# Interleaving the layer-0 memory-attention steps with the tiles of the index-query and query up-projection chunks on TensorE, ScalarE and VectorE

A Trainium2 kernel in raw Bass, reviewed for correctness before it was run.

## The reference

~~~python
import jax, jax.numpy as jnp
from jax import lax
import numpy as np
D_MODEL = 2048
BATCH = 1
SEQ = 256
DEPTH = 2
N_MIXERS = 2
HEAD_DIM = 128
N_ATTN_HEADS = 12
ATTN_WIDTH = N_ATTN_HEADS * HEAD_DIM
Q_LORA = 512
KV_LORA = 256
IDX_HEADS = 16
IDX_DIM = 64
TOPK_MAX = 256
Q_BLOCK = 128
POOL_WINDOWS = (2, 4, 8, 16)
N_POOL_GROUPS = len(POOL_WINDOWS)
POOL_WIDTH = 1536
POOL_GROUP = POOL_WIDTH // N_POOL_GROUPS
N_MEM = 256
N_MEM_HEADS = 4
MEM_WIDTH = N_MEM_HEADS * HEAD_DIM
MIX_WIDTH = ATTN_WIDTH + MEM_WIDTH
D_FF = -(-8 * D_MODEL // (3 * 256)) * 256
ATTN_SPLITS = (Q_LORA, KV_LORA, IDX_DIM, IDX_HEADS, MEM_WIDTH)
ATTN_IN = sum(ATTN_SPLITS)
POOL_IN = POOL_WIDTH + MEM_WIDTH
N_ATTN_LAYERS = (DEPTH + 1) // 2
N_POOL_LAYERS = DEPTH // 2
EPS = 1e-6
kernel_name = "dsa_pool_hybrid_trunk"
def rmsnorm(x, g):
    xf = x.astype(jnp.float32)
    y = xf * lax.rsqrt(jnp.mean(xf * xf, axis=-1, keepdims=True) + EPS)
    return (y * g.astype(jnp.float32)).astype(x.dtype)
def layernorm(x, g, b):
    xf = x.astype(jnp.float32)
    mu = jnp.mean(xf, axis=-1, keepdims=True)
    var = jnp.mean(jnp.square(xf - mu), axis=-1, keepdims=True)
    y = (xf - mu) * lax.rsqrt(var + EPS)
    return (y * g.astype(jnp.float32) + b.astype(jnp.float32)).astype(x.dtype)
def split_cols(a, sizes):
    offs = np.cumsum(sizes)[:-1].tolist()
    return jnp.split(a, offs, axis=-1)
def dsa_mixer(h, w_in, q_norm, kv_norm, w_uq, w_uk, w_uv, w_idx_uq, idx_k_norm, idx_k_bias):
    B, T, _ = h.shape
    c_q, c_kv, k_idx, w_idx, q_mem = split_cols(h @ w_in, ATTN_SPLITS)
    c_q = rmsnorm(c_q, q_norm)
    c_kv = rmsnorm(c_kv, kv_norm)
    k_idx = layernorm(k_idx, idx_k_norm, idx_k_bias)
    q = (c_q @ w_uq).reshape(B, T, N_ATTN_HEADS, HEAD_DIM)
    q_abs = jnp.einsum('bthd,hcd->bthc', q, w_uk)
    q_idx = (c_q @ w_idx_uq).reshape(B, T, IDX_HEADS, IDX_DIM)
    w_idx = w_idx * (IDX_HEADS ** -0.5 * IDX_DIM ** -0.5)
    k_top = min(TOPK_MAX, T // 4)
    n_blk = T // Q_BLOCK
    key_pos = jnp.arange(T)
    scale = HEAD_DIM ** -0.5
    def block(i):
        t0 = i * Q_BLOCK
        qi = lax.dynamic_slice_in_dim(q_idx, t0, Q_BLOCK, 1)
        wi = lax.dynamic_slice_in_dim(w_idx, t0, Q_BLOCK, 1)
        qa = lax.dynamic_slice_in_dim(q_abs, t0, Q_BLOCK, 1)
        qpos = t0 + jnp.arange(Q_BLOCK)
        s = jax.nn.relu(jnp.einsum('bqhd,bsd->bqhs', qi, k_idx))
        score = jnp.einsum('bqh,bqhs->bqs', wi, s).astype(jnp.float32)
        causal = key_pos[None, :] <= qpos[:, None]
        score = jnp.where(causal[None], score, -jnp.inf)
        _, sel = lax.top_k(score, k_top)
        valid = sel <= qpos[None, :, None]
        c_sel = jax.vmap(lambda c, ix: c[ix])(c_kv, sel)
        logits = jnp.einsum('bqhc,bqkc->bqhk', qa, c_sel).astype(jnp.float32) * scale
        logits = jnp.where(valid[:, :, None, :], logits, -jnp.inf)
        p = jax.nn.softmax(logits, axis=-1).astype(c_sel.dtype)
        return jnp.einsum('bqhk,bqkc->bqhc', p, c_sel)
    o_lat = lax.map(block, jnp.arange(n_blk))
    o_lat = o_lat.transpose(1, 0, 2, 3, 4).reshape(B, T, N_ATTN_HEADS, KV_LORA)
    o = jnp.einsum('bthc,hcd->bthd', o_lat, w_uv).reshape(B, T, ATTN_WIDTH)
    return o, q_mem
def pool_mixer(h, w_in, w_group, scale):
    B, T, _ = h.shape
    proj = h @ w_in
    u, q_mem = proj[..., :POOL_WIDTH], proj[..., POOL_WIDTH:]
    uf = u.astype(jnp.float32)
    cs = jnp.concatenate([jnp.zeros((B, 1, POOL_WIDTH), jnp.float32), jnp.cumsum(uf, axis=1)], axis=1)
    pos = jnp.arange(T)
    outs = []
    for g, w in enumerate(POOL_WINDOWS):
        sl = slice(g * POOL_GROUP, (g + 1) * POOL_GROUP)
        seg = cs[..., sl]
        start = jnp.maximum(pos + 1 - w, 0)
        total = jnp.take(seg, pos + 1, axis=1) - jnp.take(seg, start, axis=1)
        cnt = (pos + 1 - start).astype(jnp.float32)
        outs.append(total / cnt[None, :, None] - uf[..., sl])
    y = jnp.stack(outs, axis=2).astype(u.dtype)
    y = jnp.einsum('btgc,gcd->btgd', y, w_group).reshape(B, T, POOL_WIDTH) * scale
    return y, q_mem
def mem_attend(q_mem, mem_k, mem_v):
    B, T = q_mem.shape[:2]
    logits = jnp.einsum('bthd,bnhd->bhtn', q_mem, mem_k).astype(jnp.float32) * HEAD_DIM ** -0.5
    p = jax.nn.softmax(logits, axis=-1).astype(mem_v.dtype)
    return jnp.einsum('bhtn,bnhd->bthd', p, mem_v).reshape(B, T, MEM_WIDTH)
def setup_inputs(seed: int = 0) -> dict:
    key = jax.random.key(seed)
    ks = iter(jax.random.split(key, 32))
    def nrm(shape, fan_in):
        return jax.random.normal(next(ks), shape, jnp.float32) * fan_in ** -0.5
    def gain(shape):
        return 1.0 + 0.1 * jax.random.normal(next(ks), shape, jnp.float32)
    return {
        "x": jax.random.normal(next(ks), (BATCH, SEQ, D_MODEL), jnp.float32),
        "mem": jax.random.normal(next(ks), (BATCH, N_MEM, D_MODEL), jnp.float32),
        "mixer_norm": gain((DEPTH, D_MODEL)),
        "ffn_norm": gain((DEPTH, D_MODEL)),
        "final_norm": gain((D_MODEL,)),
        "mem_norm": gain((D_MODEL,)),
        "w_mem_kv": nrm((DEPTH, D_MODEL, 2 * MEM_WIDTH), D_MODEL),
        "w_out": nrm((DEPTH, MIX_WIDTH, D_MODEL), MIX_WIDTH),
        "w_gate": nrm((DEPTH, D_MODEL, D_FF), D_MODEL),
        "w_up": nrm((DEPTH, D_MODEL, D_FF), D_MODEL),
        "w_down": nrm((DEPTH, D_FF, D_MODEL), D_FF),
        "w_in_attn": nrm((N_ATTN_LAYERS, D_MODEL, ATTN_IN), D_MODEL),
        "q_norm": gain((N_ATTN_LAYERS, Q_LORA)),
        "kv_norm": gain((N_ATTN_LAYERS, KV_LORA)),
        "w_uq": nrm((N_ATTN_LAYERS, Q_LORA, ATTN_WIDTH), Q_LORA),
        "w_uk": nrm((N_ATTN_LAYERS, N_ATTN_HEADS, KV_LORA, HEAD_DIM), HEAD_DIM),
        "w_uv": nrm((N_ATTN_LAYERS, N_ATTN_HEADS, KV_LORA, HEAD_DIM), KV_LORA),
        "w_idx_uq": nrm((N_ATTN_LAYERS, Q_LORA, IDX_HEADS * IDX_DIM), Q_LORA),
        "idx_k_norm": gain((N_ATTN_LAYERS, IDX_DIM)),
        "idx_k_bias": 0.02 * jax.random.normal(next(ks), (N_ATTN_LAYERS, IDX_DIM), jnp.float32),
        "w_in_pool": nrm((N_POOL_LAYERS, D_MODEL, POOL_IN), D_MODEL),
        "w_pool_group": nrm((N_POOL_LAYERS, N_POOL_GROUPS, POOL_GROUP, POOL_GROUP), POOL_GROUP),
        "pool_scale": gain((N_POOL_LAYERS, POOL_WIDTH)),
    }
def reference(x, mem, mixer_norm, ffn_norm, final_norm, mem_norm, w_mem_kv, w_out, w_gate, w_up, w_down,
              w_in_attn, q_norm, kv_norm, w_uq, w_uk, w_uv, w_idx_uq, idx_k_norm, idx_k_bias,
              w_in_pool, w_pool_group, pool_scale):
    B, T, _ = x.shape
    mem_n = rmsnorm(mem, mem_norm)
    for i in range(DEPTH):
        h = rmsnorm(x, mixer_norm[i])
        j = i // N_MIXERS
        if i % N_MIXERS == 0:
            y, q_mem = dsa_mixer(h, w_in_attn[j], q_norm[j], kv_norm[j], w_uq[j], w_uk[j], w_uv[j],
                                 w_idx_uq[j], idx_k_norm[j], idx_k_bias[j])
        else:
            y, q_mem = pool_mixer(h, w_in_pool[j], w_pool_group[j], pool_scale[j])
        kv = mem_n @ w_mem_kv[i]
        mk = kv[..., :MEM_WIDTH].reshape(B, N_MEM, N_MEM_HEADS, HEAD_DIM)
        mv = kv[..., MEM_WIDTH:].reshape(B, N_MEM, N_MEM_HEADS, HEAD_DIM)
        m = mem_attend(q_mem.reshape(B, T, N_MEM_HEADS, HEAD_DIM), mk, mv)
        x = x + jnp.concatenate([y, m], axis=-1) @ w_out[i]
        h = rmsnorm(x, ffn_norm[i])
        x = x + (jax.nn.silu(h @ w_gate[i]) * (h @ w_up[i])) @ w_down[i]
    return rmsnorm(x, final_norm)
_drawn_inputs = setup_inputs
def setup_inputs(seed=0):
    import zlib
    import numpy as np
    out = dict(_drawn_inputs(seed))
    spreads = {}
    factors = {'mem_norm': 5.353, 'idx_k_bias': 3.301}
    for name, (base, spread) in spreads.items():
        noise = np.random.default_rng([zlib.crc32(name.encode()), seed]).standard_normal(out[name].shape)
        drawn = base * np.exp(spread * noise) if base else spread * noise
        out[name] = __import__('jax').numpy.asarray(drawn.astype(out[name].dtype))
    for name, factor in factors.items():
        out[name] = (out[name] * factor).astype(out[name].dtype)
    return out
~~~

## The kernel before

This version passed the check below.

Parts that the change does not touch are left out, as marked.

~~~python
from contextlib import ExitStack
import concourse.bass as bass
from concourse import mybir
F32 = mybir.dt.float32
F32R = mybir.dt.float32r
ACT = mybir.ActivationFunctionType
ALU = mybir.AluOpType
AX = mybir.AxisListType
P = 128
NW = 512
RING = 4
AHEAD = 3
NBANK = 4
EPS = 1e-6
LAG_P, LAG_O = 2, 3
SLOTS = LAG_P + 1
KEYS_LEAD = 2
MASKED = -1.0e30
NONCAUSAL = -1.0e38
TAKEN = -3.0e38
TAKEN_BELOW = -2.0e38
def trunk(nc, x, mem, mixer_norm, ffn_norm, final_norm, mem_norm, w_mem_kv, w_out, w_gate, w_up, w_down,
          w_in_attn, q_norm, kv_norm, w_uq, w_uk, w_uv, w_idx_uq, idx_k_norm, idx_k_bias,
          w_in_pool, w_pool_group, pool_scale, out):
    _, T, D = x.shape
    TT = T // P
    KD = D // P
    DFF = w_gate.shape[2]
    KF = DFF // P
    LAYERS = w_out.shape[0]
    NH, KVL, HD = w_uk.shape[1:]
    QL = q_norm.shape[1]
    KQ, KC = QL // P, KVL // P
    ID = idx_k_norm.shape[1]
    IH = w_idx_uq.shape[2] // ID
    MW = w_mem_kv.shape[2] // 2
    MH = MW // HD
    PW = pool_scale.shape[1]
    NG, PG = w_pool_group.shape[1], w_pool_group.shape[2]
    KG = PG // P
    TOPK = min(256, T // 4)
    ATTN_IN = w_in_attn.shape[2]
    C_KV, C_KI, C_WI, C_QM = QL, QL + KVL, QL + KVL + ID, QL + KVL + ID + IH
    SCALE = HD ** -0.5
    assert TT == 2 and HD == P and MW == NW and QL == NW and 2 * ID == P and T == 2 * P and LAYERS == 2
    assert C_QM + MW == ATTN_IN
    FFN_IT = DFF // NW
    CT_D, CT_F, CT_Q = KD // 2, KF // 2, KQ // 2
    KPC = NW // P
    TILE, CHUNK = {}, {}
    LAST = []
# ... lines 52 to 59 left out
    TILES = tiles
    X_CHUNKS = {"out0": 0, "down0": 4, "out1": 8, "down1": 12}
    HEADS = {"mem0": [(False, h) for h in range(MH)], "self0": [(True, h) for h in range(NH)],
             "mem1": [(False, h) for h in range(MH)]}
    HEADS_BEFORE = {"mem0": 0, "self0": MH, "mem1": MH + NH}
    JOB, TR = {}, {}
    def add(name, count, split=False, first=0):
        for n in range(first, first + count):
            if split:
                TR[name, n] = len(TR)
            JOB[name, n] = len(JOB)
    def keys_before(s):
        return [hp for hp in range(NH // 2) if max(0, 2 * hp - KEYS_LEAD) == s]
    def add_step(group, s):
        for what, lag in (("logits", 0), ("probs", LAG_P), ("output", LAG_O)):
            if 0 <= s - lag < len(HEADS[group]):
                add(f"{what}_{group}", 1, what == "output", s - lag)
    add("memT", KD, True)
    add("mk0", MH)
    add("h0", KD, True)
    add("mk1", MH)
    add("cq", KQ, True)
    add("ckv", KC)
    add("kidx", 1)
    add("qmem0", MH)
    MEM_STEPS = MH + LAG_O
    add_step("mem0", 0)
    add("qidx0", KPC)
    add_step("mem0", 1)
    add_step("mem0", 2)
    add("qidx1", KPC)
    add_step("mem0", 3)
    add("q0", KPC)
    for s in range(4, MEM_STEPS):
        add_step("mem0", s)
    add("score", IH)
    add("q1", KPC)
    add("q2", KPC)
    add("v", TT * NH // 4)
    for s in range(NH + LAG_O):
        for hp in keys_before(s):
            add("k", 1, first=hp)
        add_step("self0", s)
    add("f0", KD, True)
    add("hid0", KPC * FFN_IT, True)
    add("h1", KD, True)
    add("qmem1", MH)
    for s in range(MEM_STEPS):
        add_step("mem1", s)
    add("pool", 2 * KPC)
    add("group", 2 * KG, True)
    add("pool", KPC, first=2 * KPC)
    add("group", 2 * KG, True, first=2 * KG)
    add("f1", KD, True)
    add("hid1", KPC * FFN_IT, True)
    def kt_of(is_self, h):
        return h if is_self else NH + h
    def spans(is_self):
        return ((0, P), (P, P + T)) if is_self else ((0, T), (T, 2 * T))
    SPAN = P + T
    IN1_ORDER = [3, 0, 1, 2]
    with ExitStack() as ctx:
        def sb(name, shape, dt=F32):
            return ctx.enter_context(nc.sbuf_tensor(name, shape, dt))
        def sem(name):
            return ctx.enter_context(nc.semaphore(name))
# ... lines 126 to 133 left out
        GROWS = dict(mix=0, ffn=LAYERS * KD, q=2 * LAYERS * KD)
# ... lines 135 to 138 left out
        NGR = GROWS["kb"] + 1
# ... lines 140 to 154 left out
        def gcol(name, k):
            return gain[:, GROWS[name] + k:GROWS[name] + k + 1]
        def place(off, name, shape, dt=F32):
            with ExitStack() as s:
                if off:
                    s.enter_context(nc.sbuf_tensor(f"pad_{name}", [P, off // 4], F32))
                return s.enter_context(nc.sbuf_tensor(name, shape, dt))
        KB = 1024
        H = 0
# ... lines 164 to 170 left out
        M = H + 32 * KB
# ... lines 172 to 178 left out
        lg = place(m, "lg", [P, SLOTS, TT * T])
        cq_hi = place(m, "cq_hi", [P, KQ, T], F32R)
        cq_lo = place(m + 4 * KB, "cq_lo", [P, KQ, T], F32R)
        qmemT = place(m + 8 * KB, "qmemT", [P, MH, T])
        m += 12 * KB
# ... lines 184 to 203 left out
        psum = ctx.enter_context(nc.psum_tensor("psum", [P, 4 + NBANK, NW], F32))
# ... lines 205 to 244 left out
        FFN_NORM = (F0, F1)
        GAIN_LOADS = 9
        def fp(ap):
            return ap.bitcast(F32)
        def wait_chunk(eng, c):
            eng.wait_ge(tile_used, LAST[c] + 1)
# ... lines 251 to 257 left out
        def bank_of(name, n=0):
            return bank[JOB[name, n] % NBANK]
        def emptied_by(name, n=0):
            return emptied[JOB[name, n] % NBANK]
        def first(c):
            return LAST[c - 1] + 1 if c else 0
        def chunk_width(c):
            return C_QM - QL if c == CHUNK["in0"] + 1 else NW
        def tile_width(t):
            c = CHUNK["in0"] + 1
            return C_QM - QL if first(c) <= t <= LAST[c] else NW
        LG = {"mem0": lg_mem, "self0": lg, "mem1": lg}
        PT = {"mem0": pT_mem, "self0": stage, "mem1": stage}
# ... lines 271 to 319 left out
        def _(pool):
# ... lines 321 to 364 left out
            pool.wait_ge(scored, TT * IH)
            for qb, (a, b) in enumerate(spans(True)):
                pool.affine_select(out=work[:, a:b], in_=acc[:, a:b], compare_op=ALU.is_ge, fill=NONCAUSAL,
                                   base=qb * P, pattern=[[-1, b - a]], channel_multiplier=1).then_inc(causal, 1)
            for qb, (a, b) in enumerate(spans(True)):
                pool.wait_ge(mask_raw, qb + 1)
                pool.affine_select(out=maskb[:, a:b], in_=maskb[:, a:b], compare_op=ALU.is_ge, fill=MASKED,
# ... lines 372 to 400 left out
        def _(act):
# ... lines 402 to 408 left out
            def convert_until(end):
                while nxt[0] < min(end, TILES):
                    convert(nxt[0])
                    nxt[0] += 1
            def convert_for(c, n):
                convert_until(first(c) + n + AHEAD)
            def hi_of(name, n, dst, scale):
                wait_job(act, name, n)
                act.activation(dst, bank_of(name, n)[:, 0:T], ACT.Copy, scale=scale).then_inc(tr_hi, 1)
            def squares(src, junk, norm, part):
                for tt in range(TT):
                    ins = act.activation(junk(tt), src(tt), ACT.Square, accum_out=ssq[:, norm, tt, part])
                return ins
            def take(c, dst, c0, norm=None):
                w = chunk_width(c)
# ... lines 424 to 430 left out
            def pair(c, tt, a, b):
                return psum[:, 2 * (c % 2) + tt, a:b]
            act.dma_start(grow_mem[:, :], rows(mem_norm)).then_inc(gain_mem_in, 16)
            act.wait_ge(gains_ready, 1)
# ... lines 435 to 438 left out
            for q in range(4):
                convert_until(2 * AHEAD + 1 + q)
                ins = squares(lambda tt: memt[:, tt, q * NW:(q + 1) * NW], lambda tt: memt[:, tt, q * NW:(q + 1) * NW], MEM, slice(q, q + 1))
            ins.then_inc(ssq_ready, 1)
            c = CHUNK["mem0"]
# ... lines 444 to 446 left out
            for q in range(4):
                convert_for(c + 1, q + 1)
                act.wait_ge(x_in[q], 16)
                ins = squares(lambda tt: xres[:, tt, q * NW:(q + 1) * NW], lambda tt: memt[:, tt, q * NW:(q + 1) * NW], X0, slice(q, q + 1))
            ins.then_inc(ssq_ready, 1)
            act.wait_ge(gains_ready, 2)
            def first_input(k0):
                for k in range(k0, k0 + KPC):
                    hi_of("h0", k, h_hi[:, k, :], gcol("mix", k))
            convert_for(c + 1, 6)
            first_input(0)
            convert_until(LAST[c + 1] + 1 + AHEAD)
            take(c + 1, mv0, 0, MEM)
            c = CHUNK["mem1"]
            convert_for(c, 3)
            first_input(4)
            convert_for(c, 5)
            first_input(8)
            convert_until(LAST[c] + 1 + AHEAD)
            wait_job(act, "mk0", MH - 1)
            take(c, stage, 0, MEM)
            convert_for(c + 1, 3)
            first_input(12)
            convert_until(LAST[c + 1] + 1 + AHEAD)
# ... lines 471 to 481 left out
            c += 1
            convert_for(c, 6)
            for k in range(KQ):
                hi_of("cq", k, cq_hi[:, k, :], gcol("q", k))
            convert_until(LAST[c] + 1 + AHEAD)
            wait_chunk(act, c)
# ... lines 488 to 499 left out
            c += 1
            convert_for(c, 5)
            wait_job(act, "kidx")
            act.activation(kidxT[:, :], bank_of("kidx")[:, 0:T], ACT.Identity, scale=gcol("ki", 0),
                           bias=gcol("kb", 0)).then_inc(emptied_by("kidx"), 1)
            convert_until(LAST[c] + 1 + AHEAD)
            take(c, proj, C_QM, X0)
            def attend(group, s):
                order, lg, pT = HEADS[group], LG[group], PT[group]
                if 0 <= s - LAG_P < len(order):
                    n = s - LAG_P
                    width = spans(order[n][0])[-1][1]
                    wait_job(act, f"probs_{group}", n)
                    if n >= 2:
                        wait_job(act, f"output_{group}", n - 2)
                    act.activation(pT[:, n % 2, 0:width], bank_of(f"probs_{group}", n)[:, 0:width],
                                   ACT.Copy).then_inc(emptied_by(f"probs_{group}", n), 1)
                if 0 <= s - LAG_O:
                    n = s - LAG_O
                    hi_of(f"output_{group}", n, mix_hi[:, kt_of(*order[n]), :], 1.0)
                if s < len(order):
                    slot = s % SLOTS
                    act.wait_ge(lg_ready, HEADS_BEFORE[group] + s + 1)
                    for qb, (a, b) in enumerate(spans(order[s][0])):
                        ins = act.activation(lg[:, slot, a:b], lg[:, slot, a:b], ACT.Exp, bias=lmax[:, slot, qb:qb + 1],
                                             accum_out=lsum[:, slot, qb:qb + 1])
                    ins.then_inc(exp_done, 1)
            c = CHUNK["idx"]
            convert_until(LAST[c] + 1 + AHEAD)
            act.wait_ge(ssq_ready, KIDX + 1)
            take(c, stage, 0)
            convert_until(LAST[c + 1] + 1 + AHEAD)
            take(c + 1, proj, 0)
            attend("mem0", 0)
            attend("mem0", 1)
            c = CHUNK["uq"]
            convert_until(LAST[c] + 1 + AHEAD)
            wait_job(act, "qidx0", KPC - 1)
            take(c, stage, 0)
            attend("mem0", 2)
            convert_until(LAST[c + 1] + 1 + AHEAD)
            wait_job(act, "qidx1", KPC - 1)
            take(c + 1, proj, 0)
            attend("mem0", 3)
            attend("mem0", 4)
            convert_until(LAST[c + 2] + 1 + AHEAD)
            wait_job(act, "q0", KPC - 1)
            take(c + 2, stage, 0)
            attend("mem0", 5)
            attend("mem0", 6)
            for h in range(IH):
                wait_job(act, "score", h)
                if h >= 2:
                    act.wait_ge(scored, TT * (h - 1))
                act.activation(relus[:, h % 2, :], bank_of("score", h)[:, 0:SPAN], ACT.Relu).then_inc(emptied_by("score", h), 1)
            for n in range(2):
                for k in range(KPC):
                    wait_job(act, f"q{n + 1}", k)
                    act.activation(qT[:, (n + 1) * KPC + k, :], bank_of(f"q{n + 1}", k)[:, 0:T],
                                   ACT.Copy).then_inc(emptied_by(f"q{n + 1}", k), 1)
            for j in range(TT * NH // 4):
                wait_job(act, "v", j)
                st, hc = j % TT, j // TT
                act.activation(v[:, st, hc * NW:(hc + 1) * NW], bank_of("v", j), ACT.Copy).then_inc(emptied_by("v", j), 1)
            for s in range(NH):
                for hp in keys_before(s):
                    wait_job(act, "k", hp)
                    act.activation(kT[:, 2 * hp:2 * hp + 2, :], bank_of("k", hp).rearrange("p (h s) -> p h s", h=2),
                                   ACT.Copy).then_inc(emptied_by("k", hp), 1)
                attend("self0", s)
            def residual(name, per, norm, next_input=None):
                c0 = CHUNK[name]
                for n in range(D // NW):
                    convert_until(LAST[c0 + n] + 1 + AHEAD)
                    if next_input:
                        for k in range(KPC * n, KPC * (n + 1)):
                            hi_of(next_input[0], k, h_hi[:, k, :], gcol(next_input[1], next_input[2] + k))
                    act.wait_ge(x_new, X_CHUNKS[name] + n + 1)
                    squares(lambda tt: xres[:, tt, n * NW:(n + 1) * NW], lambda tt: pair(c0 + n, tt, 0, NW), norm,
                            slice(n, n + 1)).then_inc(taken[n % 2], 1)
            def ffn(layer):
# ... lines 581 to 602 left out
            for n in range(LAG_O):
                convert_for(c, n + 1)
                attend("self0", NH + n)
            residual("out0", CT_D, F0, ("f0", "ffn", 0))
# ... lines 607 to 616 left out
            take_in1(1)
            for s in range(MEM_STEPS):
                convert_for(c + 2, s + 1)
                attend("mem1", s)
            take_in1(2)
            convert_for(c + 3, 5)
            group(0)
            convert_for(c + 3, 6)
            group(1)
            take_in1(3)
            for g in (2, 3):
                convert_for(c + 4, g)
                group(g)
            residual("out1", CT_D, F1, ("f1", "ffn", KD))
# ... lines 631 to 638 left out
        def _(dve):
            seq = [0]
            def did(ins):
                seq[0] += 1
                ins.then_inc(dve_seq, 1)
                return seq[0]
            def convert(t, more=0):
                s, w = t % RING, tile_width(t)
# ... lines 647 to 649 left out
            def convert_until(end):
                while nxt[0] < min(end, TILES):
                    convert(nxt[0])
                    nxt[0] += 1
            def convert_for(c, n):
                convert_until(first(c) + n + AHEAD)
            def lo_of(name, n, dst, hi, scale):
# ... lines 657 to 675 left out
            def mem_keys(l, dst):
                convert_for(CHUNK[f"mem{l}"] + 1, 4)
                for h in range(MH):
                    copy_of(f"mk{l}", h, dst[:, h, :])
            c = CHUNK["mem0"]
            mem_keys(0, mk0T)
            convert_for(c + 1, 6)
            first_input(0)
            c = CHUNK["mem1"]
            convert_for(c, 3)
            first_input(4)
            convert_for(c, 5)
            first_input(8)
            convert_for(c + 1, 3)
            first_input(12)
            mem_keys(1, mk1T)
# ... lines 692 to 697 left out
            c += 1
            convert_for(c, 6)
            for k in range(KQ):
                lo_of("cq", k, cq_lo[:, k, :], cq_hi[:, k, :], gcol("q", k))
            convert_until(LAST[c] + 1 + AHEAD)
            wait_taken(dve, c)
# ... lines 704 to 711 left out
            c += 1
            convert_for(c, 3)
            dve.wait_ge(rstd_ready, KIDX + 1)
            for tt in range(TT):
                dve.tensor_scalar(kdup[:, tt, 1, :], kdup[:, tt, 0, :], rstd[:, KIDX, tt:tt + 1], None, ALU.mult).then_inc(kv_normed, 1)
                dve.tensor_scalar(kdup[:, tt, 0, :], kdup[:, tt, 0, :], rstd[:, KIDX, tt:tt + 1], None, ALU.mult).then_inc(kv_normed, 1)
            convert_for(c, 5)
            for k in range(KC):
                wait_job(dve, "ckv", k)
                dve.tensor_scalar(ckvT[:, k, :], bank_of("ckv", k)[:, 0:T], gcol("kv", k), None, ALU.mult).then_inc(emptied_by("ckv", k), 1)
            def attend(group, s):
                order, lg = HEADS[group], LG[group]
                if s < len(order):
                    is_self, h = order[s]
                    slot, both = s % SLOTS, spans(is_self)
                    width = both[-1][1]
                    if is_self and h == 0:
                        dve.wait_ge(causal, 2 * TT)
                    wait_job(dve, f"logits_{group}", s)
                    if s >= SLOTS:
                        wait_job(dve, f"probs_{group}", s - SLOTS)
                    src, dst = bank_of(f"logits_{group}", s)[:, 0:width], lg[:, slot, 0:width]
                    if is_self:
                        ins = dve.scalar_tensor_tensor(out=dst, in0=src, scalar=SCALE, in1=maskb[:, :], op0=ALU.mult, op1=ALU.add)
                    else:
                        ins = dve.tensor_scalar(dst, src, SCALE, None, ALU.mult)
                    ins.then_inc(emptied_by(f"logits_{group}", s), 1)
                    wait_emptied(dve, f"logits_{group}", s)
                    for qb, (a, b) in enumerate(both):
                        ins = dve.tensor_reduce(out=lmax[:, slot, qb:qb + 1], in_=lg[:, slot, a:b], axis=AX.X, op=ALU.max, negate=True)
                    ins.then_inc(lg_ready, 1)
                if 0 <= s - 1 < len(order):
                    slot = (s - 1) % SLOTS
                    dve.wait_ge(exp_done, HEADS_BEFORE[group] + s)
                    dve.wait_ge(dve_seq, did(dve.reciprocal(linv[:, slot, :], lsum[:, slot, :])))
                    for qb, (a, b) in enumerate(spans(order[s - 1][0])):
                        ins = dve.tensor_scalar(lg[:, slot, a:b], lg[:, slot, a:b], linv[:, slot, qb:qb + 1], None, ALU.mult)
                    ins.then_inc(p_ready, 1)
                if 0 <= s - LAG_O:
                    n = s - LAG_O
                    kt = kt_of(*order[n])
                    lo_of(f"output_{group}", n, mix_lo[:, kt, :], mix_hi[:, kt, :], 1.0)
            c = CHUNK["idx"]
            convert_until(LAST[c] + 1 + AHEAD)
            for h in range(MH):
                copy_of("qmem0", h, qmemT[:, h, :])
            convert_until(LAST[c + 1] + 1 + AHEAD)
            attend("mem0", 0)
            for k in range(KPC):
                copy_of("qidx0", k, qidxT[:, k, :])
            attend("mem0", 1)
            c = CHUNK["uq"]
            convert_until(LAST[c] + 1 + AHEAD)
            attend("mem0", 2)
            for k in range(KPC):
                copy_of("qidx1", k, qidxT[:, KPC + k, :])
            convert_until(LAST[c + 1] + 1 + AHEAD)
            attend("mem0", 3)
            for k in range(KPC):
                copy_of("q0", k, qT[:, k, :])
            attend("mem0", 4)
            convert_until(LAST[c + 2] + 1 + AHEAD)
            attend("mem0", 5)
            attend("mem0", 6)
            for h in range(IH):
                wait_emptied(dve, "score", h)
                for qb, (a, b) in enumerate(spans(True)):
                    w = widx[:, qb, h:h + 1]
                    if h == 0:
                        dve.tensor_scalar(acc[:, a:b], relus[:, 0, a:b], w, None, ALU.mult).then_inc(scored, 1)
                    else:
                        dve.wait_ge(scored, TT * (h - 1) + qb + 1)
                        dve.scalar_tensor_tensor(out=acc[:, a:b], in0=relus[:, h % 2, a:b], scalar=w, in1=acc[:, a:b],
                                                 op0=ALU.mult, op1=ALU.add).then_inc(scored, 1)
            written = [None, None]
            for r in range(TOPK // 8):
                best = []
                for qb, (a, b) in enumerate(spans(True)):
                    if r == 0:
                        dve.wait_ge(causal, qb + 1)
                    else:
                        dve.wait_ge(dve_seq, written[qb])
                    best.append(did(dve.max(out=max8[:, qb, :], in_=work[:, a:b])))
                for qb, (a, b) in enumerate(spans(True)):
                    dve.wait_ge(dve_seq, best[qb])
                    written[qb] = did(dve.match_replace(out=work[:, a:b], in_to_replace=max8[:, qb, :], in_values=work[:, a:b],
                                                        imm_value=TAKEN))
            for qb, (a, b) in enumerate(spans(True)):
                dve.wait_ge(dve_seq, written[qb])
                dve.tensor_scalar(maskb[:, a:b], work[:, a:b], TAKEN_BELOW, MASKED, ALU.is_gt, ALU.mult).then_inc(mask_raw, 1)
            for s in range(NH):
# ... lines 803 to 822 left out
            def ffn(layer):
                t0, c0, job0, norm = TILE[f"ffn{layer}"], CHUNK[f"ffn{layer}"], JOB[f"hid{layer}", 0], FFN_NORM[layer]
                tr0 = TR[f"hid{layer}", 0]
                flat = lambda h, kt: h[:, bass.ds(kt, 1), :].rearrange("p a t -> p (a t)")
                with dve.Fori(0, FFN_IT) as i:
                    for k in range(2 * CT_D):
# ... lines 829 to 843 left out
            for n in range(LAG_O):
                convert_for(c, n + 1)
                attend("self0", NH + n)
            residual("out0", ("f0", "ffn", 0))
# ... lines 848 to 850 left out
            def group(g):
                for n in range(g * KG, (g + 1) * KG):
                    lo_of("group", n, mix_lo[:, n, :], mix_hi[:, n, :], gcol("pool", n))
            convert_for(c + 1, 3)
            for h in range(MH):
                copy_of("qmem1", h, qmemT[:, h, :])
            dve.wait_ge(counts_ready, 1)
            dve.reciprocal(rcnt[:, :], rcnt[:, :]).then_inc(rcnt_ready, 1)
            for s in range(MEM_STEPS):
                convert_for(c + 2, s + 1)
                attend("mem1", s)
            convert_for(c + 3, 2)
            for k in range(2 * KPC):
                copy_of("pool", k, yT[:, k, :])
            convert_for(c + 3, 5)
            group(0)
            convert_for(c + 3, 6)
            group(1)
            convert_for(c + 4, 1)
            for k in range(2 * KPC, 3 * KPC):
                copy_of("pool", k, yT[:, k, :])
            for g in (2, 3):
                convert_for(c + 4, g)
                group(g)
            residual("out1", ("f1", "ffn", KD))
# ... lines 876 to 884 left out
        def _(pe):
            def products(t, n, hi, lo, p, tiles_in_chunk, more=0):
# ... lines 887 to 894 left out
                ins.then_inc(tile_used, 1)
            def chunk(c, hi, lo, before={}, needs={}):
                per = LAST[c] - first(c) + 1
                if c >= 2:
# ... lines 899 to 905 left out
            def bank_for(name, n=0):
                j = JOB[name, n]
                if j >= NBANK:
                    pe.wait_ge(emptied[j % NBANK], j // NBANK)
                return bank[j % NBANK]
            def transposes(name, src, k0, number, n0=0):
                for n in range(number):
# ... lines 913 to 916 left out
            def k_jobs(name, tiles):
                return {n: [(name, 2 * n), (name, 2 * n + 1)] for n in tiles}
            def memory(k0):
                def run():
# ... lines 921 to 925 left out
                    if k0 == KD - KPC:
                        pe.wait_ge(gains_in, 16 * GAIN_LOADS)
                        pe.wait_ge(gains_ready, 1)
                        pe.transpose(psum[:, 3, 0:NGR], grow[:, :], ident[0:NGR, 0:NGR]).then_inc(gains_T, 1)
                return run
            pe.wait_ge(ident_ready, 1)
            c = CHUNK["mem0"]
            chunk(c, mix_hi, mix_lo, {0: memory(0), 1: memory(4), 3: memory(8), 5: memory(12)}, k_jobs("memT", range(CT_D)))
            pe.wait_ge(gains_ready, 2)
            def mem_keys(l):
                def run():
                    wait_taken(pe, CHUNK[f"mem{l}"])
                    transposes(f"mk{l}", stage, 0, MH)
                return run
            def first_input(k0):
                def run():
                    pe.wait_ge(x_in[k0 // KPC], 16)
                    transposes("h0", xres, k0, KPC, k0)
                return run
            chunk(c + 1, mix_hi, mix_lo, {4: mem_keys(0), 6: first_input(0)})
            chunk(c + 2, mix_hi, mix_lo, {3: first_input(4), 5: first_input(8)})
            chunk(c + 3, mix_hi, mix_lo, {3: first_input(12), 4: mem_keys(1)})
            c = CHUNK["in0"]
            chunk(c, h_hi, h_lo, {}, k_jobs("h0", range(CT_D)))
            def latent_queries():
                pe.wait_ge(cq_normed, TT)
                transposes("cq", proj, 0, KQ)
            def latent_keys():
# ... lines 954 to 956 left out
                transposes("kidx", kdup[:, :, :, :].rearrange("p t a d -> p t (a d)"), 0, 1)
            chunk(c + 1, h_hi, h_lo, {6: latent_queries})
            chunk(c + 2, h_hi, h_lo, {5: latent_keys})
            def attend(group, s):
                order, lg, pT = HEADS[group], LG[group], PT[group]
                layer = int(group[-1])
                mkT, mv = ((mk0T, mv0), (mk1T, mv1))[layer]
                if s < len(order):
# ... lines 965 to 972 left out
                    b = bank_for(f"logits_{group}", s)
                    for qb, (a, e) in enumerate(spans(is_self)):
                        ins = pe.matmul(b[:, a:e], q[:, h, qb * P:(qb + 1) * P], k[:, h, 0:e - a], start=True, stop=True)
                    ins.then_inc(job_done, 1)
                if 0 <= s - LAG_P < len(order):
                    n = s - LAG_P
                    b = bank_for(f"probs_{group}", n)
                    pe.wait_ge(p_ready, HEADS_BEFORE[group] + n + 1)
                    at = 0
                    for st in range(TT):
                        for a, e in spans(order[n][0]):
                            if a + st * P < e:
                                ins = pe.transpose(b[:, at:at + P], lg[:, n % SLOTS, a + st * P:a + (st + 1) * P], ident[:, :])
                                at += P
                    ins.then_inc(job_done, 1)
                if 0 <= s - LAG_O:
                    n = s - LAG_O
                    is_self, h = order[n]
                    b = bank_for(f"output_{group}", n)
                    wait_emptied(pe, f"probs_{group}", n)
                    vals, q0 = (v, P) if is_self else (mv, 0)
                    pe.matmul(b[:, 0:T], vals[:, 0, h * HD:(h + 1) * HD], pT[:, n % 2, 0:T], start=True, stop=False)
                    pe.matmul(b[:, q0:T], vals[:, 1, h * HD:(h + 1) * HD], pT[:, n % 2, T:2 * T - q0], start=False,
                              stop=True).then_inc(job_done, 1)
            c = CHUNK["idx"]
            chunk(c, cq_hi, cq_lo, {}, {0: [("cq", k) for k in range(KQ)]})
            wait_taken(pe, CHUNK["in0"] + 2)
            transposes("qmem0", proj[:, :, C_QM:ATTN_IN], 0, MH)
            chunk(c + 1, cq_hi, cq_lo)
            wait_taken(pe, CHUNK["mem0"] + 1)
            attend("mem0", 0)
            wait_taken(pe, c)
            transposes("qidx0", stage, 0, KPC)
            attend("mem0", 1)
            c = CHUNK["uq"]
            chunk(c, cq_hi, cq_lo)
            attend("mem0", 2)
            wait_taken(pe, c - 1)
            transposes("qidx1", proj, 0, KPC)
            chunk(c + 1, cq_hi, cq_lo)
            attend("mem0", 3)
            wait_taken(pe, c)
            transposes("q0", stage, 0, KPC)
            attend("mem0", 4)
            chunk(c + 2, cq_hi, cq_lo)
            attend("mem0", 5)
            attend("mem0", 6)
            wait_emptied(pe, "kidx")
            for h in range(IH):
                wait_emptied(pe, f"qidx{h // 2 // KPC}", h // 2 % KPC)
                b, r = bank_for("score", h), ID * (h % 2)
                for qb, (a, e) in enumerate(spans(True)):
                    ins = pe.matmul(b[:, a:e], qidxT[r:r + ID, h // 2, qb * P:(qb + 1) * P], kidxT[r:r + ID, 0:e - a],
                                    start=True, stop=True)
                ins.then_inc(job_done, 1)
            wait_taken(pe, c + 1)
            transposes("q1", proj, 0, KPC)
            wait_taken(pe, c + 2)
            transposes("q2", stage, 0, KPC)
            pe.wait_ge(ukv_in, 16 * 2 * KC)
            for k in range(KC):
                wait_emptied(pe, "ckv", k)
            for j in range(TT * NH // 4):
                b, st, hc = bank_for("v", j), j % TT, j // TT
                for ct in range(KC):
                    ins = pe.matmul(b, ckvT[:, ct, st * P:(st + 1) * P], uv[:, ct, 4 * hc:4 * hc + 4, :].rearrange("p h d -> p (h d)"),
                                    start=(ct == 0), stop=(ct == KC - 1))
                ins.then_inc(job_done, 1)
            for s in range(NH):
                for hp in keys_before(s):
                    b = bank_for("k", hp)
                    for e in range(2):
                        for ct in range(KC):
                            ins = pe.matmul(b[:, e * T:(e + 1) * T], uk[:, ct, 2 * hp + e, :], ckvT[:, ct, :],
# ... lines 1047 to 1049 left out
            def new_input(name, x_chunks, n):
                def run():
                    pe.wait_ge(x_new, x_chunks + n + 1)
                    transposes(name, xres, KPC * n, KPC, KPC * n)
                return run
            def hidden_of(layer, i):
                c0, job0 = CHUNK[f"ffn{layer}"], JOB[f"hid{layer}", 0]
# ... lines 1057 to 1063 left out
            def ffn(layer):
                t0, c0, name = TILE[f"ffn{layer}"], CHUNK[f"ffn{layer}"], f"f{layer}"
                chunk(c0, h_hi, h_lo, {1: new_input(name, X_CHUNKS[f"out{layer}"], 3)}, k_jobs(name, range(CT_D)))
                chunk(c0 + 1, h_hi, h_lo)
                with pe.Fori(1, FFN_IT) as i:
                    for half in range(2):
# ... lines 1070 to 1074 left out
            def out_product(layer, before, needs):
                c, name, xc = CHUNK[f"out{layer}"], f"f{layer}", X_CHUNKS[f"out{layer}"]
                chunk(c, mix_hi, mix_lo, before, needs)
                for n in range(1, 4):
                    chunk(c + n, mix_hi, mix_lo, {1: new_input(name, xc, n - 1)})
            def down_product(layer, name):
                c, xc, hid = CHUNK[f"down{layer}"], X_CHUNKS[f"down{layer}"], f"hid{layer}"
                chunk(c, hid_hi, hid_lo, {1: lambda: hidden_of(layer, FFN_IT - 1)}, k_jobs(hid, range(CT_F)))
                for n in range(1, 4):
                    chunk(c + n, hid_hi, hid_lo, {1: new_input(name, xc, n - 1)} if name else {})
            out_product(0, {1 + n: lambda n=n: attend("self0", NH + n) for n in range(LAG_O)},
                        {n: [(f"output_{'self0' if k < NH else 'mem0'}", k % NH) for k in (2 * n, 2 * n + 1)] for n in range(CT_D)})
            ffn(0)
            down_product(0, "h1")
            def pooled(k0, number, u_chunk):
                def run():
# ... lines 1091 to 1093 left out
                    for ct in range(k0, k0 + number):
                        b, g = bank_for("pool", ct), ct // KG
                        pe.matmul(b[:, 0:T], u1[:, 0, ct * P:(ct + 1) * P], bandA[:, g, :], start=True, stop=False)
                        pe.matmul(b[:, P:T], u1[:, 1, ct * P:(ct + 1) * P], bandC[:, g, :], start=False, stop=True).then_inc(job_done, 1)
                return run
            def grouped(g):
                def run():
# ... lines 1101 to 1103 left out
                    for dt in range(KG):
# ... lines 1105 to 1108 left out
                        ins.then_inc(job_done, 1)
                return run
            def memory_queries():
                wait_taken(pe, CHUNK["in1"])
                transposes("qmem1", u1[:, :, PW:D], 0, MH)
            c = CHUNK["in1"]
            chunk(c, h_hi, h_lo, {1: new_input("h1", X_CHUNKS["down0"], 3)}, k_jobs("h1", range(CT_D)))
            chunk(c + 1, h_hi, h_lo, {3: memory_queries})
            wait_taken(pe, CHUNK["mem1"] + 1)
            chunk(c + 2, h_hi, h_lo, {s + 1: lambda s=s: attend("mem1", s) for s in range(MEM_STEPS)})
            chunk(c + 3, h_hi, h_lo, {2: pooled(0, 2 * KPC, c + 2), 5: grouped(0), 6: grouped(1)})
            out_product(1, {1: pooled(2 * KPC, KPC, c + 3), 2: grouped(2), 3: grouped(3)},
                        {n: [("group", k) if k < NH else ("output_mem1", k - NH) for k in (2 * n, 2 * n + 1)] for n in range(CT_D)})
            ffn(1)
            down_product(1, None)
INPUTS = ["x", "mem", "mixer_norm", "ffn_norm", "final_norm", "mem_norm", "w_mem_kv", "w_out", "w_gate", "w_up", "w_down",
          "w_in_attn", "q_norm", "kv_norm", "w_uq", "w_uk", "w_uv", "w_idx_uq", "idx_k_norm", "idx_k_bias",
          "w_in_pool", "w_pool_group", "pool_scale"]
def kernel(**inputs):
# ... lines 1128 to 1132 left out
    for name in INPUTS:
        a = np.ascontiguousarray(inputs[name])
        arrays[f"in_{name}"] = a
        args.append(nc.dram_tensor(f"in_{name}", a.shape, mybir.dt.from_np(a.dtype), kind="ExternalInput").ap())
    y = nc.dram_tensor("y", arrays["in_x"].shape, F32, kind="ExternalOutput").ap()
    trunk(nc, *args, y)
    result = run_bass_kernel_spmd(nc, [arrays], core_ids=[0])
    return result.results[0]["y"]
~~~

## The change

The layer-0 memory attention used to run between whole weight chunks, which left TensorE waiting on softmax work. The change hands its seven steps to the `idx` and `uq` chunks through the `before` dictionary, and ScalarE and VectorE run the same steps after matching amounts of weight conversion. The job list is reordered so that step 4 precedes `q0`, which keeps bank and semaphore numbering in TensorE's issue order.

~~~diff
--- before.py
+++ after.py
@@ -88,10 +88,11 @@
     add_step("mem0", 1)
     add_step("mem0", 2)
     add("qidx1", KPC)
     add_step("mem0", 3)
+    add_step("mem0", 4)
     add("q0", KPC)
-    for s in range(4, MEM_STEPS):
+    for s in range(5, MEM_STEPS):
         add_step("mem0", s)
     add("score", IH)
     add("q1", KPC)
     add("q2", KPC)
@@ -523,31 +524,32 @@
                     for qb, (a, b) in enumerate(spans(order[s][0])):
                         ins = act.activation(lg[:, slot, a:b], lg[:, slot, a:b], ACT.Exp, bias=lmax[:, slot, qb:qb + 1],
                                              accum_out=lsum[:, slot, qb:qb + 1])
                     ins.then_inc(exp_done, 1)
+            def attend_between(c, steps):
+                for n, s in enumerate(steps):
+                    convert_for(c, 1 + n)
+                    attend("mem0", s)
             c = CHUNK["idx"]
             convert_until(LAST[c] + 1 + AHEAD)
             act.wait_ge(ssq_ready, KIDX + 1)
             take(c, stage, 0)
+            attend_between(c + 1, (0,))
             convert_until(LAST[c + 1] + 1 + AHEAD)
             take(c + 1, proj, 0)
-            attend("mem0", 0)
-            attend("mem0", 1)
             c = CHUNK["uq"]
+            attend_between(c, (1, 2))
             convert_until(LAST[c] + 1 + AHEAD)
             wait_job(act, "qidx0", KPC - 1)
             take(c, stage, 0)
-            attend("mem0", 2)
+            attend_between(c + 1, (3, 4))
             convert_until(LAST[c + 1] + 1 + AHEAD)
             wait_job(act, "qidx1", KPC - 1)
             take(c + 1, proj, 0)
-            attend("mem0", 3)
-            attend("mem0", 4)
+            attend_between(c + 2, (5, 6))
             convert_until(LAST[c + 2] + 1 + AHEAD)
             wait_job(act, "q0", KPC - 1)
             take(c + 2, stage, 0)
-            attend("mem0", 5)
-            attend("mem0", 6)
             for h in range(IH):
                 wait_job(act, "score", h)
                 if h >= 2:
                     act.wait_ge(scored, TT * (h - 1))
@@ -750,30 +752,31 @@
                 if 0 <= s - LAG_O:
                     n = s - LAG_O
                     kt = kt_of(*order[n])
                     lo_of(f"output_{group}", n, mix_lo[:, kt, :], mix_hi[:, kt, :], 1.0)
+            def attend_between(c, steps):
+                for n, s in enumerate(steps):
+                    convert_for(c, 1 + n)
+                    attend("mem0", s)
             c = CHUNK["idx"]
             convert_until(LAST[c] + 1 + AHEAD)
             for h in range(MH):
                 copy_of("qmem0", h, qmemT[:, h, :])
+            attend_between(c + 1, (0,))
             convert_until(LAST[c + 1] + 1 + AHEAD)
-            attend("mem0", 0)
             for k in range(KPC):
                 copy_of("qidx0", k, qidxT[:, k, :])
-            attend("mem0", 1)
             c = CHUNK["uq"]
+            attend_between(c, (1, 2))
             convert_until(LAST[c] + 1 + AHEAD)
-            attend("mem0", 2)
             for k in range(KPC):
                 copy_of("qidx1", k, qidxT[:, KPC + k, :])
+            attend_between(c + 1, (3, 4))
             convert_until(LAST[c + 1] + 1 + AHEAD)
-            attend("mem0", 3)
             for k in range(KPC):
                 copy_of("q0", k, qT[:, k, :])
-            attend("mem0", 4)
+            attend_between(c + 2, (5, 6))
             convert_until(LAST[c + 2] + 1 + AHEAD)
-            attend("mem0", 5)
-            attend("mem0", 6)
             for h in range(IH):
                 wait_emptied(dve, "score", h)
                 for qb, (a, b) in enumerate(spans(True)):
                     w = widx[:, qb, h:h + 1]
@@ -997,27 +1000,22 @@
             c = CHUNK["idx"]
             chunk(c, cq_hi, cq_lo, {}, {0: [("cq", k) for k in range(KQ)]})
             wait_taken(pe, CHUNK["in0"] + 2)
             transposes("qmem0", proj[:, :, C_QM:ATTN_IN], 0, MH)
-            chunk(c + 1, cq_hi, cq_lo)
+            def steps(*which):
+                return {1 + n: lambda s=s: attend("mem0", s) for n, s in enumerate(which)}
             wait_taken(pe, CHUNK["mem0"] + 1)
-            attend("mem0", 0)
+            chunk(c + 1, cq_hi, cq_lo, steps(0))
             wait_taken(pe, c)
             transposes("qidx0", stage, 0, KPC)
-            attend("mem0", 1)
             c = CHUNK["uq"]
-            chunk(c, cq_hi, cq_lo)
-            attend("mem0", 2)
+            chunk(c, cq_hi, cq_lo, steps(1, 2))
             wait_taken(pe, c - 1)
             transposes("qidx1", proj, 0, KPC)
-            chunk(c + 1, cq_hi, cq_lo)
-            attend("mem0", 3)
+            chunk(c + 1, cq_hi, cq_lo, steps(3, 4))
             wait_taken(pe, c)
             transposes("q0", stage, 0, KPC)
-            attend("mem0", 4)
-            chunk(c + 2, cq_hi, cq_lo)
-            attend("mem0", 5)
-            attend("mem0", 6)
+            chunk(c + 2, cq_hi, cq_lo, steps(5, 6))
             wait_emptied(pe, "kidx")
             for h in range(IH):
                 wait_emptied(pe, f"qidx{h // 2 // KPC}", h // 2 % KPC)
                 b, r = bank_for("score", h), ID * (h % 2)
~~~

## The check

The check is the build for the chip, then a run in the instruction-level simulator with its race detector on. The run must end, and the outputs must be finite and agree with the reference within bounds. The ways it can end:

A. it passes
B. a data race: two accesses to the same memory (SBUF, PSUM or DRAM) that nothing orders, a PSUM bank conflict among them
C. a semaphore race: a wait that different increments can meet, or an increment or clear that is not ordered with a wait and can change what the wait sees
D. deadlock or hang: instructions wait on each other for ever, whether the build finds the cycle, the simulator stops, or the run times out
E. NaN or inf turns up in an output or on the way
F. wrong values: finite, but they differ from the reference by more than the check allows
G. a read of memory that was never written or still holds another tile's data, or an access out of bounds
H. the build refuses the kernel: no space, an operand or instruction that the hardware rules do not allow, or a check of the builder such as low-precision accumulation
I. the chip stops the program with an error

## The review, before the run

**Job order.** The new list is `qmem0` 47–50, L0 51, `qidx0` 52–55, L1 56, L2 57, P0 58, `qidx1` 59–62, L3 63, P1 64, O0 65, P2 66, O1 67, `q0` 68–71, P3 72, O2 73, O3 74, `score` 75 onward. This matches TensorE's intended order: step 0, `qidx0`, steps 1–2, `qidx1`, steps 3–4, `q0`, steps 5–6. ScalarE and VectorE follow the same order. `bank_of`, `bank_for` and `wait_job` agree as long as TensorE issues every listed job.

**Does TensorE issue every step? This place deserves the least trust.** `steps(1, 2)` gives `{1: step 1, 2: step 2}`. A weight tile holds two k-tiles, as `k_jobs` shows with `2 * n` and `2 * n + 1`. `CT_Q = KQ // 2` is 2, so each `idx` or `uq` chunk has `per` = 2 tiles, numbered 0 and 1.

Key 1 runs before the second tile. Key 2 lies past the last tile. Every earlier caller stays inside its chunk: keys reach at most 7 on eight-tile chunks, as in `{s + 1: ... for s in range(MEM_STEPS)}`. The body of `chunk` is not shown and is not changed. If it loops over `range(per)`, as the name `before` suggests, steps 2, 4 and 6 are never issued.

The other engines still run them: `attend_between(c, (1, 2))` calls `attend` for both steps directly.

**Consequence with numbers, if key 2 is ignored.**
- After L1, `job_done` is 57. L2 and P0 are missing, and the four `qidx1` transposes raise it to 61.
- VectorE's L2 wait (58) and ScalarE's P0 wait (59) are met by `qidx1` transposes. They consume banks 1 and 2, which hold old `qidx0` data.
- Those reads span 512 columns, while the visible earlier jobs in these banks used `0:T`. Never-written PSUM may therefore be read as NaN before the stall.
- Step 3 issues L3, P1 and O0, so `job_done` becomes 64. ScalarE waits for P1 at 65.
- Step 4 is also missing, so TensorE goes to `q0` job 68 in bank 0. It needs `emptied[0] >= 17`, and the 17th increment is ScalarE's P1 evacuation.
- ScalarE needs one more TensorE job, and TensorE needs ScalarE's evacuation. Neither can move.

**Checked and found safe, assuming every step is issued.**
- Weight ring: `convert_for(c, 1 + n)` reaches at most tile `first(c) + n + 3`. Its four-slot predecessor is `first(c) + n - 1`, which TensorE has used before the step at key `1 + n`.
- `stage` and `proj`: the waits on `qidx0`, `qidx1` and `q0` still precede the overwriting `take` calls. Step 0 only delays `take(c + 1, proj, 0)`.
- `mv0`: `wait_taken(pe, CHUNK["mem0"] + 1)` now precedes the chunk containing step 0.
- Softmax chain: VectorE raises `lg_ready`, ScalarE `exp_done`, and VectorE's next step `p_ready`. TensorE's P(n) comes two steps after L(n), so no cycle arises.
- `lg_mem` and `pT_mem` keep their slot waits. Their placement is not shown; step 0 moves earlier by only one tile.
- PSUM: chunk accumulators use banks 0–3 and jobs use 4–7, so an attention step between tiles does not touch an open accumulation group. The Trainium skill's PSUM page confines the clearing of `has_written` bits to the bank being written.
- Shapes, dtypes, operands and arithmetic are unchanged; the build has nothing new to refuse.

A pass requires `chunk` to run a callback whose key equals `per`, and no visible line shows that. The dropped steps would most likely end in a stall, with a NaN or unwritten-memory report as the earlier alternative.

Chances: A 0.23, B 0.02, C 0.01, D 0.50, E 0.09, F 0.02, G 0.11, H 0.01, I 0.01.

Forecast: D.

## The result

The version read memory that it had not written, or went out of bounds.

~~~text
RuntimeError: Attempt to read data for psum tensor psum (id: 1) accessed memory that's partially uninitialized
~~~

## The repair

A later version passed the same check. Against the failing version:

~~~diff
--- before.py
+++ after.py
@@ -520,20 +520,20 @@
                     hi_of(f"output_{group}", n, mix_hi[:, kt_of(*order[n]), :], 1.0)
                 if s < len(order):
                     slot = s % SLOTS
                     act.wait_ge(lg_ready, HEADS_BEFORE[group] + s + 1)
                     for qb, (a, b) in enumerate(spans(order[s][0])):
                         ins = act.activation(lg[:, slot, a:b], lg[:, slot, a:b], ACT.Exp, bias=lmax[:, slot, qb:qb + 1],
                                              accum_out=lsum[:, slot, qb:qb + 1])
                     ins.then_inc(exp_done, 1)
             def attend_between(c, steps):
-                for n, s in enumerate(steps):
-                    convert_for(c, 1 + n)
+                for n, s in enumerate(steps, CT_Q - len(steps)):
+                    convert_for(c, n)
                     attend("mem0", s)
             c = CHUNK["idx"]
             convert_until(LAST[c] + 1 + AHEAD)
             act.wait_ge(ssq_ready, KIDX + 1)
             take(c, stage, 0)
             attend_between(c + 1, (0,))
             convert_until(LAST[c + 1] + 1 + AHEAD)
             take(c + 1, proj, 0)
             c = CHUNK["uq"]
@@ -748,20 +748,20 @@
                     dve.wait_ge(dve_seq, did(dve.reciprocal(linv[:, slot, :], lsum[:, slot, :])))
                     for qb, (a, b) in enumerate(spans(order[s - 1][0])):
                         ins = dve.tensor_scalar(lg[:, slot, a:b], lg[:, slot, a:b], linv[:, slot, qb:qb + 1], None, ALU.mult)
                     ins.then_inc(p_ready, 1)
                 if 0 <= s - LAG_O:
                     n = s - LAG_O
                     kt = kt_of(*order[n])
                     lo_of(f"output_{group}", n, mix_lo[:, kt, :], mix_hi[:, kt, :], 1.0)
             def attend_between(c, steps):
-                for n, s in enumerate(steps):
-                    convert_for(c, 1 + n)
+                for n, s in enumerate(steps, CT_Q - len(steps)):
+                    convert_for(c, n)
                     attend("mem0", s)
             c = CHUNK["idx"]
             convert_until(LAST[c] + 1 + AHEAD)
             for h in range(MH):
                 copy_of("qmem0", h, qmemT[:, h, :])
             attend_between(c + 1, (0,))
             convert_until(LAST[c + 1] + 1 + AHEAD)
             for k in range(KPC):
                 copy_of("qidx0", k, qidxT[:, k, :])
@@ -996,19 +996,19 @@
                     vals, q0 = (v, P) if is_self else (mv, 0)
                     pe.matmul(b[:, 0:T], vals[:, 0, h * HD:(h + 1) * HD], pT[:, n % 2, 0:T], start=True, stop=False)
                     pe.matmul(b[:, q0:T], vals[:, 1, h * HD:(h + 1) * HD], pT[:, n % 2, T:2 * T - q0], start=False,
                               stop=True).then_inc(job_done, 1)
             c = CHUNK["idx"]
             chunk(c, cq_hi, cq_lo, {}, {0: [("cq", k) for k in range(KQ)]})
             wait_taken(pe, CHUNK["in0"] + 2)
             transposes("qmem0", proj[:, :, C_QM:ATTN_IN], 0, MH)
             def steps(*which):
-                return {1 + n: lambda s=s: attend("mem0", s) for n, s in enumerate(which)}
+                return {n: lambda s=s: attend("mem0", s) for n, s in enumerate(which, CT_Q - len(which))}
             wait_taken(pe, CHUNK["mem0"] + 1)
             chunk(c + 1, cq_hi, cq_lo, steps(0))
             wait_taken(pe, c)
             transposes("qidx0", stage, 0, KPC)
             c = CHUNK["uq"]
             chunk(c, cq_hi, cq_lo, steps(1, 2))
             wait_taken(pe, c - 1)
             transposes("qidx1", proj, 0, KPC)
             chunk(c + 1, cq_hi, cq_lo, steps(3, 4))
~~~

## Which parts matter

Each of these was run through the same check:

- only the part of the repair at lines 529 to 530 (from `for n, s in enumerate(steps):`) of the failing version: deadlocked ("DeadlockException: Deadlock detected! / simulate(): machine quiescent with 33 timeline(s) still parked — deadlock: /   core 0 I-11852: parked on SemWait { wait: SyncWait { sync_type: semaphore, id: 105, ant_name: Some("lo_ready"), wait_mode: sem_ge_reg, wait_value: None, wait_reg: Some("SP_tmp_203") }, receive_overhead_ns: 0 }")
- only the part of the repair at lines 757 to 758 (from `for n, s in enumerate(steps):`) of the failing version: read memory that it had not written, or went out of bounds, as before
- only the part of the repair at lines 1005 to 1005 (from `return {1 + n: lambda s=s: attend("mem0", s) for n, s in enumerate(whi`) of the failing version: passed the check

## Why

**The fault.** `steps` on TensorE returns `{1 + n: lambda s=s: attend("mem0", s) for n, s in enumerate(which)}`. With two steps the keys are 1 and 2. The `idx` and `uq` chunks have `CT_Q = KQ // 2` = 2 tiles, numbered 0 and 1, so key 2 names no tile. Steps 2, 4 and 6 were therefore never issued. The body of `chunk` is left out, but one run settles this: changing only that line made the check pass. ScalarE and VectorE call `attend` directly, so their code still held all seven steps.

**How the message arises.**
- By the job list, the second step's logits (L1) are job 56, L2 is 57, P0 is 58 and `qidx1` is 59 to 62.
- TensorE issues L1, raising `job_done` to 57. It skips L2 and P0 and goes on to the `qidx1` transposes.
- Job 59 uses bank 3 and needs `emptied[3] >= 14`, which the `qidx0` copies give. It raises `job_done` to 58.
- That is the count VectorE needs for L2, if `wait_job` waits for the job number plus one. VectorE then reads bank 57 % 4 = 1 through `bank_of(f"logits_{group}", s)[:, 0:width]`, and `width` is 512 for `mem0`.
- Bank 1 last held job 53, a `qidx0` transpose. The earlier jobs in that bank whose reads are printed are consumed over `0:T`, which is 256 columns. L0 went to bank 3 and L1 to bank 0, so columns 256 to 511 of bank 1 had no visible writer. The words "partially uninitialized" fit this.
- P0 has the same defect. Job 60 raises `job_done` to 59, and ScalarE reads 512 columns of bank 2.

The message names neither bank nor instruction, so it does not settle which of the two reads stopped the run. L2's count is reached one job earlier.

**The repair.** The part that cures it is `return {n: lambda s=s: attend("mem0", s) for n, s in enumerate(which, CT_Q - len(which))}`. Two steps get keys 0 and 1, and one step keeps key 1. Every job in the list is now issued, so the counts again mean the jobs they were meant for. This is a cure: L2 and P0 write their banks before anyone reads them.

The two `attend_between` edits only delay weight conversion by one tile where two steps share a chunk. They are not needed, since the TensorE line alone passed. There, `convert_for(c, 1 + n)` still goes no further than tile `first(c) + n + 3`. Its ring predecessor is `first(c) + n - 1`, which TensorE uses before that step, now at key `n` in the two-step chunks.

The VectorE edit alone left the same error. The ScalarE edit alone deadlocked. A likely reading follows, with the `convert` bodies left out:
- In VectorE's code, `convert_for(c, 1)` stands before step 1. It asks for tile `first(uq) + 3`, whose low part presumably needs ScalarE's high part.
- In ScalarE's code, the edited `convert_for(c, 0)` adds no tile. Step 1 follows, with `act.wait_ge(lg_ready, ...)`.
- So VectorE would wait for a tile that ScalarE converts only after step 1, while ScalarE would wait in step 1 for VectorE's `lg_ready`. This comes before the L2 read.

The printed `lo_ready` wait is one of 33 parked timelines. It fits this reading without proving it. On this reading the ScalarE edit needs the VectorE edit beside it.

## On a chip

Yes. The Trainium skill's PSUM page says PSUM contents persist between kernels of one process and read 0.0 in the first kernel of a fresh one, so the same reads would return stale values or zeros as logits and probabilities without an error. By the code's counts the kernel would then hang at `q0`: TensorE's job 68 needs `emptied[0] >= 17`, whose last increment is ScalarE's evacuation of P1, while ScalarE needs `job_done` at 65 and TensorE has reached 64 (not run).

## The review in hindsight

The review named the cause, that key 2 lies past the last tile and "steps 2, 4 and 6 are never issued", but chose D over G. It also had the failing reads: "Those reads span 512 columns, while the visible earlier jobs in these banks used `0:T`."

The step that went wrong is "Never-written PSUM may therefore be read as NaN before the stall", which left as a possibility something its own numbers order. VectorE's L2 wait is met by job 59, and the stall it worked out is at job 68, which TensorE reaches only after L2 and P0 have been consumed: jobs 61 and 62 need `emptied[1]` and `emptied[2]` from those very reads. So the unwritten columns had to be read first. Following that order, with the columns 256 to 511 of banks 1 and 2 that it had already noted as having no visible writer, would have put the read ahead of the stall.

The review left open whether the read would give a NaN or a report of unwritten memory; the run stopped at the read itself.

## What to carry to other kernels

When work moves into a table keyed by loop position, compare the largest key with the trip count of every loop that receives the table, above all when one helper serves loops of different length. A dropped producer under a shared counting semaphore need not stall at once: later jobs can satisfy the count, and consumers then read a bank the missing job never filled. To tell which failure comes first, follow the counts in order and check at each consumer which columns have been written, before looking for the eventual stall.
